# A change to a kernel

A Trainium2 kernel in raw Bass. Each change is traced through the code before it is run; then its result is given, and at the end why.

## The inputs

From the reference program:

~~~python
D_MODEL = 1024
BATCH = 1
SEQ = 256
DEPTH = 1
N_FOX_HEADS = 8
FOX_HEAD_DIM = 64
FOX_WIDTH = N_FOX_HEADS * FOX_HEAD_DIM
N_DIFF_HEADS = 4
DIFF_QK_DIM = 64
DIFF_V_DIM = 2 * DIFF_QK_DIM
DIFF_QK_WIDTH = N_DIFF_HEADS * 2 * DIFF_QK_DIM
DIFF_WIDTH = N_DIFF_HEADS * DIFF_V_DIM
MIX_WIDTH = FOX_WIDTH + DIFF_WIDTH
IN_SIZES = (FOX_WIDTH, FOX_WIDTH, FOX_WIDTH, N_FOX_HEADS,
            DIFF_QK_WIDTH, DIFF_QK_WIDTH, DIFF_WIDTH)
IN_WIDTH = sum(IN_SIZES)
IN_SPLITS = tuple(int(v) for v in np.cumsum(IN_SIZES)[:-1])
ROPE_THETA = 500000.0
ROPE_DIM = DIFF_QK_DIM // 4
D_FF = 2816
FFN_RESIDUAL_WEIGHT = 0.5
Q_BLOCK = 128
RMS_EPS = 1e-6
HG_HEADS = 8
HG_DK = 128
HG_DV = 128
HG_WIDTH = HG_HEADS * HG_DK
HG_CHUNK = 64
AT_HEADS = 8
AT_DH = 128
AT_WIDTH = AT_HEADS * AT_DH
MOBA_BLOCK = 256
MOBA_TOPK = 3
Q_CHUNK = 16
REL_BUCKETS = 32
REL_MAX_DIST = 128
D_FF_2 = -(-8 * D_MODEL // (3 * 256)) * 256
N_BRANCH = 2
NORM_EPS = 1e-6
IN_COLS = sum(IN_SIZES_2)
def setup_inputs(seed=0):
    out = dict(first_inputs(seed))
    for name, value in second_inputs(seed + 1).items():
        if name != "x":
            out[name + "_2"] = value
    return out
def setup_inputs(seed=0):
    import zlib
    import numpy as np
    out = dict(_drawn_inputs(seed))
    spreads = {}
    factors = {'ffn1_post_g': 3.858,
     'mix_post_g': 3.547,
     'fox_forget_b': 8.0,
     'diff_lambda_q1': 8.0,
     'diff_subln_g': 4.626,
     'ffn2_pre_g': 5.476,
     'ffn2_post_g': 7.928,
     'attn_norm_g_2': 5.625,
     'hg_out_norm_g_2': 8.0,
     'q_norm_g_2': 8.0,
     'k_norm_g_2': 8.0,
     'rel_bias_table_2': 5.003,
     'ffn_norm_g_2': 5.363}
    for name, (base, spread) in spreads.items():
        noise = np.random.default_rng([zlib.crc32(name.encode()), seed]).standard_normal(out[name].shape)
        drawn = base * np.exp(spread * noise) if base else spread * noise
        out[name] = __import__('jax').numpy.asarray(drawn.astype(out[name].dtype))
    for name, factor in factors.items():
        out[name] = (out[name] * factor).astype(out[name].dtype)
    return out
~~~

## The kernel

This version passes the check below. Parts that the changes do not touch are left out, as marked.

~~~python
from contextlib import ExitStack
import numpy as np
import concourse.bass as bass
from concourse import mybir
F32 = mybir.dt.float32
F32R = mybir.dt.float32r
BF16 = mybir.dt.bfloat16
U8 = mybir.dt.uint8
ALU = mybir.AluOpType
ACT = mybir.ActivationFunctionType
AX = mybir.AxisListType.X
P = 128
S = 256
TT = S // P
D = 1024
KT = D // P
D_FF = 2816
FC = 256
NC = D_FF // FC
BLK = 512
RING = 3
PIECE = 2048
# ... lines 23 to 25 left out
REL_BUCKETS, REL_MAX_DIST = 32, 128
# ... lines 27 to 31 left out
TOEP = 384
AUG = 64 + 2
FQ, FK, FV, DQ, DK, DV, MIX = (512 * n for n in range(7))
# ... lines 35 to 54 left out
C_END = 608
# ... lines 56 to 71 left out
G_TURN, G_QG, G_KG, G_GAM, G_END = 0, 72, 73, 74, 90
def constants():
    c = np.zeros((P, C_END), np.float32)
    row, col = np.arange(P)[:, None], np.arange(P)[None, :]
    c[:, C_ID:C_ID + P] = row == col
    c[:, C_TRI:C_TRI + P] = row <= col
    c[:, C_ONES:C_ONES + P] = 1.0
    c[:, C_MASK:C_MASK + P] = np.where(col > row, MASKED, 0.0)
    inv = np.float32(ROPE_THETA) ** (-np.arange(0, 16, 2, dtype=np.float32) / np.float32(16))
    ang = np.arange(S, dtype=np.float32)[:, None] * inv[None, :].astype(np.float32)
    for t in range(TT):
        c[:, C_COS + 8 * t:C_COS + 8 * t + 8] = np.cos(ang[t * P:(t + 1) * P])
        c[:, C_SIN + 8 * t:C_SIN + 8 * t + 8] = np.sin(ang[t * P:(t + 1) * P])
    c[:, C_SAME:C_SAME + HALF] = row % HALF == np.arange(HALF)[None, :]
    lv = np.zeros((P, N_RADIX, QN), np.float32)
    for r, m in enumerate(RADIX):
        for i, (at, n) in enumerate(((QX, 3 * m), (QY, 2 * m), (QZ, m))):
            of_block = (np.arange(n * HALF // (4 * m)) // n)[None, :]
            lv[:, r, at:at + of_block.size] = (row % HALF // (4 * m) == of_block) & (row // m % 4 == i)
    dist = 255 - np.arange(S)
    exact = REL_BUCKETS // 2
    nf = np.maximum(dist, 1).astype(np.float32)
    large = exact + (np.log(nf / exact) / np.log(REL_MAX_DIST / exact) * (REL_BUCKETS - exact)).astype(np.int32)
    bucket = np.where(dist < exact, dist, np.minimum(large, REL_BUCKETS - 1))
    hot = (np.arange(REL_BUCKETS)[:, None] == bucket[None, :]).astype(np.float32)
    return c, lv, hot
def per(ap, m):
# ... lines 99 to 105 stand in the diff
        def sem(name):
            return ctx.enter_context(nc.semaphore(name))
        level = sb("level", [P, N_RADIX, QN], U8)
        id16 = sb("id16", [P, P], BF16)
        mx = sb("mx", [P, 8])
        nmx = sb("nmx", [P, 8])
        x = sb("x", [P, TT, D])
        raw = sb("raw", [P, RING, PIECE])
        whi = sb("whi", [P, RING, PIECE], F32R)
        wlo = sb("wlo", [P, RING, PIECE], F32R)
        act_in = sb("act_in", [P, KT, 2, S], F32R)
        act_hi, act_lo = act_in[:, :, 0, :], act_in[:, :, 1, :]
        xs = sb("xs", [P, TT, D])
        tmp = sb("tmp", [P, 2, BLK])
        junk = sb("junk", [P, D], BF16)
        post = sb("post", [P, D])
        with nc.sbuf_tensor("proj_rounded", [P, TT, PROJ], F32R) as proj_rounded:
            pass
        proj = sb("proj", [P, TT, PROJ])
        with ExitStack() as ffn_part:
            sil, hid = (ffn_part.enter_context(nc.sbuf_tensor(n, [P, TT, FC], F32)) for n in ("sil", "hid"))
# ... lines 127 to 129 left out
        q_sb = sb("att_q", [P, 2, S])
        k_sb = sb("att_k", [P, 2, S])
        e_sb = sb("att_e", [P, 2, 3 * P])
        pT_sb = sb("att_pT", [P, 2, 3 * P])
        dec_sb = sb("att_dec", [P, 2, 3 * P])
        fixed = sb("fixed", [P, G_END + C_END])
# ... lines 136 to 147 stand in the diff
        lam = sb("lam", [P, 8])
        sums = sb("sums", [P, 62])
        post_ms = sb("post_ms", [P, TT])
        ms = sb("ms", [P, 32])
        rstd = sb("rstd", [P, 60])
        warm = sb("warm", [P, 5])
        den = sb("den", [P, 4])
        rden = sb("rden", [P, 12])
        acc = ctx.enter_context(nc.psum_tensor("acc", [P, TT, 2, BLK], F32))
        gu = ctx.enter_context(nc.psum_tensor("gu", [P, TT, BLK], F32))
        tp = ctx.enter_context(nc.psum_tensor("tp", [P, 2, BLK], F32))
        def block_banks(g):
            b = g - 6
            if b < 6:
                return [gu, acc[:, 0, :, :], acc[:, 1, :, :], acc[:, 0, :, :], tp, acc[:, 0, :, :]][g] if b < 0 else \
                    [gu, acc[:, 0, :, :], acc[:, 1, :, :]][b % 3]
            return [gu, tp][b % 2] if b < 14 else [acc[:, 0, :, :], tp][b % 2]
        def evac_n(g):
            return g + 1 - (4 if g > 7 else 0)
        def head_banks(n):
            return [acc[:, 1, :, :], gu, acc[:, 0, :, :], acc[:, 1, :, :], gu, acc[:, 0, :, :], acc[:, 1, :, :], tp][n]
# ... lines 169 to 176 left out
        part_in = [sem(f"part_in{i}") for i in range(4)]
        tile_turned, tile_hi, tile_lo = sem("tile_turned"), sem("tile_hi"), sem("tile_lo")
        part_hi, part_lo, warm_ready, fixed_in = sem("part_hi"), sem("part_lo"), sem("warm_ready"), sem("fixed_in")
        head_in, bias_parts_in, tail_in = sem("head_in"), sem("bias_parts_in"), sem("tail_in")
        raw_in = [sem(f"raw_in{s}") for s in range(RING)]
        hi_ready, lo_ready, piece_used = sem("hi_ready"), sem("lo_ready"), sem("piece_used")
        row_product, row_copied, row_padded = sem("row_product"), sem("row_copied"), sem("row_padded")
# ... lines 184 to 186 left out
        act_hi_ready, act_lo_ready = sem("act_hi_ready"), sem("act_lo_ready")
# ... lines 188 to 240 left out
        turned = acc[:, 1, :, :]
        def pair(p):
            return (1, 0, 2)[p // 4], p % 4
        def score_banks(p):
            return tp if p in (4, 6) else gu
# ... lines 246 to 249 left out
        def late_half(p, h):
            return gu[:, h, 0:S] if pair(p)[0] == 1 else late(p)[:, h * S:(h + 1) * S]
        def early_half(p, h):
            return gu[:, h, S:S + P] if pair(p)[0] == 1 else early(p)[:, h * P:(h + 1) * P]
        def late_both(p):
            return gu[:, :, 0:S] if pair(p)[0] == 1 else heads(late(p), 2)
        def early_both(p):
            return gu[:, :, S:S + P] if pair(p)[0] == 1 else heads(early(p), 2)
        def o_place(p, h, t):
            if pair(p)[0] == 0:
                return score_banks(p)[:, 1, S + (2 * h + t) * 64:S + (2 * h + t + 1) * 64]
            if pair(p)[0] == 1:
                return gu[:, 1 - t, 0:P]
            return gu[:, 0, (2 * h + t) * P:(2 * h + t + 1) * P]
        def wout_banks(b):
            return (acc[:, 0, :, :], tp)[b]
        def total(m, t, b):
            return wout_banks(b)[:, t, :] if m == 1 else acc[:, t, b, :]
# ... lines 268 to 290 left out
        fox_q, fox_k = ([heads(proj[:, t, at:at + 4 * S], 4) for at in (FOX_EVEN, FOX_ODD)] for t in range(TT))
        decay_rows = xs[0:8, 1, 0:S]
        def fill_bank(u, i):
            if u == T_WOUT:
                return (gu if i < 2 else acc[:, 1, :, :])[:, i % 2, :]
            return {T_FFN2: acc[:, 1, :, :], T_WHG: acc[:, 1, :, :], T_WOUT2: gu}.get(u, tp)[:, i % 2, :]
        def rows_joined(banks):
            return banks.rearrange("p two (a m) -> p a two m", m=64)
        def first_bank(i, a):
            return tp[:, a // 2, a % 2 * P:(a % 2 + 1) * P] if i else acc[:, a // 2, a % 2, 0:P]
        def first_place(i, a):
            t, h = FILLS[T_FFN1][i]
            return [x[:, 4 * h + a, t * P:(t + 1) * P] for x in (act_hi, act_lo)]
        def first_gain(i, a):
            at = G_TURN + 4 * FILLS[T_FFN1][i][1] + a
            return cols[:, at:at + 1]
        def scaled_n(f):
            return f - 1
        def turned_place(u, t, h):
# ... lines 310 to 315 left out
        gate, row = tmp[:, 0, :].rearrange("p (a n) -> p a n", a=2), tmp[:, 1, 0:S]
        turned_rstd, turned_hid = acc[:, 1, 0, 0:S], acc[:, 1, 1, :].rearrange("p (a n) -> p a n", a=2)
# ... lines 318 to 328 left out
        for name in ("pre0", "post0", "pre1", "diff", "post1", "pre2", "post2", "pre3", "moba_q", "moba_k", "hg",
# ... lines 330 to 332 left out
            elif name in ("moba_q", "moba_k"):
# ... lines 334 to 376 left out
        def _(sp):
            def load(k, r, parts):
                if k >= RING:
                    sp.wait_ge(lo_ready, k - RING + 1 + 3 * r)
                for dst, src in parts:
                    sp.dma_start(dst, src).then_inc(raw_in[k % RING], 16)
            def gate_up(f, k, r, c, j):
                dst = raw[:, k % RING, :].rearrange("p (k n) -> p k n", k=4)
                load(k, r, [(dst[:, :, w * FC:(w + 1) * FC],
                             m.rearrange("(k p) n -> p k n", p=P)[:, 4 * j:4 * j + 4, bass.ds(c * FC, FC)])
                            for w, m in enumerate((wg_d[f], wu_d[f]))])
            def gate_or_up(w, k, r, c):
                dst = raw[:, k % RING, :].rearrange("p (k n) -> p k n", k=KT)
                load(k, r, [(dst[:, 4 * a:4 * a + 4, :],
                             w.rearrange("(k p) n -> p k n", p=P)[:, 4 * a:4 * a + 4, bass.ds(c * FC, FC)])
                            for a in range(2)])
            def down(f, k, r, c):
                dst = raw[:, k % RING, :].rearrange("p (k n) -> p k n", k=2)
                load(k, r, [(dst[:, w, :], wd_d[f][bass.ds(c * FC + w * P, P), :]) for w in range(2)])
            def x_part(t, h):
                sp.dma_start(x[:, t, h * BLK:(h + 1) * BLK], x_d[t * P:(t + 1) * P, h * BLK:(h + 1) * BLK])\
# ... lines 398 to 404 stand in the diff
            def first_pieces():
                x_part(0, 0)
                half_piece(0, 0)
                x_part(1, 0)
                half_piece(0, 1)
                x_part(0, 1)
# ... lines 411 to 413 left out
            def ffn(f, n0):
# ... lines 415 to 419 left out
                gate_or_up(wg_d[f], n0 + 2, 0, 1)
                if f == 0:
                    sp.dma_start(fixed[:, G_END + P:], fixed_d[:, G_END + P:]).then_inc(fixed_in, 16)
                gate_or_up(wu_d[f], n0 + 3, 0, 1)
                down(f, n0 + 4, 0, 0)
                with sp.Fori(2, NC - 1) as c:
                    gate_or_up(wg_d[f], n0 + 5, c - 2, c)
                    down(f, n0 + 6, c - 2, c - 1)
                    gate_or_up(wu_d[f], n0 + 7, c - 2, c)
# ... lines 429 to 433 left out
            def wide(w, k, r, col, j):
                dst = raw[:, k % RING, :].rearrange("p (k n) -> p k n", k=4)
                src = w.rearrange("(k p) n -> p k n", p=P)
                load(k, r, [(dst[:, 2 * a:2 * a + 2, :], src[:, 4 * j + 2 * a:4 * j + 2 * a + 2, bass.ds(col, BLK)])
                            for a in range(2)])
            def two_blocks(w, n0, order):
                for n, (b, j) in enumerate(order):
# ... lines 441 to 445 left out
            def post_gain(m):
# ... lines 447 to 450 left out
                sp.dma_start(post[:, :], post_d[m:m + 1, :].to_broadcast([P, D])).then_inc(post_in, 16)
            ffn(0, N_FFN1)
            post_gain(0)
            for n, group in enumerate(WIN_GROUPS):
# ... lines 455 to 464 left out
            for n in range(HG_PIECES):
                gate_or_up(win2_d, N_WIN2 + 4 + n, 0, (HF if n < 4 else HQ) // FC + n % 4)
# ... lines 467 to 472 left out
            for t in range(TT):
                for b in range(2):
                    for c in range(2 if t and b else 1):
                        sp.wait_ge(x_half, bank_n(4, t, b) + c)
                        at = slice(b * BLK + c * S, b * BLK + (c + 1) * S) if t and b else slice(b * BLK, (b + 1) * BLK)
                        sp.dma_start(out_d[t * P:(t + 1) * P, at], x[:, t, at]).then_inc(out_in, 16)
            sp.wait_ge(out_in, 16 * (2 * TT + 1))
        @block.tensor
        def _(pe):
# ... lines 482 to 513 left out
            def turn_by_rows(banks, a, src):
                for n in range(2):
                    at = slice(64 * n, 64 * n + 64)
                    mm = pe.transpose(banks[:, n, 64 * a:64 * a + 64], src[at, :], idn[at, at])
                return mm
            def fill(u, i, src):
# ... lines 520 to 523 left out
                for a in range(4):
                    mm = pe.transpose(fill_bank(u, i)[:, a * P:(a + 1) * P], src(t, 4 * h + a), idn)
                mm.then_inc(turn_full, 1)
            def fills(u, src, *which):
                for i in which:
                    fill(u, i, src)
# ... lines 530 to 536 left out
            def warm_up(n):
                for _ in range(n):
                    pe.matmul(gu[:, 1, :], junk[:, 0:P], junk[:, 0:BLK], start=True, stop=True)
            def first_block():
                u = T_FFN1
                def turn(i):
                    t, h = FILLS[u][i]
                    pe.wait_ge(x_in[2 * t + h], 16)
                    if i >= 2:
                        fill(u, i, from_x)
# ... lines 547 to 553 stand in the diff
                    w_hi, w_lo = (w.rearrange("p (k n) -> p k n", k=4)[:, a, :] for w in split_weights(j))
                    hi, lo = (place[:, a, :] for place in turned_place(u, t, j))
                    pe.matmul(gu[:, t, :], hi, w_hi, start=j == 0 and a == 0, stop=False)
                    pe.matmul(gu[:, t, :], lo, w_hi, start=False, stop=False)
                    if rests is not None:
                        pe.wait_ge(*rests)
                    return pe.matmul(gu[:, t, :], hi, w_lo, start=False, stop=j == 1 and a == 3)
                pe.wait_ge(warm_ready, 1)
                warm_up(7)
# ... lines 563 to 570 stand in the diff
                    product(0, 0, a, rests=(part_lo, 1 + a))
                    if a == 0:
# ... lines 573 to 579 stand in the diff
                pe.wait_ge(part_hi, 3)
                product(0, 0, 2, rests=(part_lo, 3))
                pe.wait_ge(hi_ready, 1)
                product(0, 0, 3, rests=(lo_ready, 1))
                filled(u, 2)
                product(0, 1, 2)
# ... lines 586 to 618 left out
            def ffn(f, n0, u_next):
# ... lines 620 to 626 left out
                def turn_last(t):
                    pe.wait_ge(h_ready, h0 + 2 * NC - 1 + t)
                    for a in range(2):
                        mm = pe.transpose(gu[:, t, a * P:(a + 1) * P], hid[:, t, a * P:(a + 1) * P], idn)
# ... lines 631 to 650 left out
                def down(k, r, hT, first, t, ends=False):
# ... lines 652 to 654 left out
                    for a in range(2):
                        for b in range(2):
                            mm = three(acc[:, t, b, :], *hT(a, t), w_hi[:, a, b * BLK:(b + 1) * BLK],
# ... lines 658 to 661 left out
                def last_down(k, t):
# ... lines 663 to 665 left out
                    for b in range(2):
                        if t and b and u_next is None:
                            for c in range(2):
                                at = slice(b * BLK + c * S, b * BLK + (c + 1) * S)
                                for a in range(2):
                                    mm = three(gu[:, c, 0:S], *of_last(a, t), w_hi[:, a, at], w_lo[:, a, at],
# ... lines 672 to 674 left out
                        for a in range(2):
                            mm = three(acc[:, t, b, :], *of_last(a, t), w_hi[:, a, b * BLK:(b + 1) * BLK],
# ... lines 677 to 685 left out
                features(n0 + 2, 0, tp)
                turn_rstd()
                turn_hidden()
                features(n0 + 3, 0, gu)
# ... lines 690 to 693 left out
                with pe.Fori(2, NC - 1) as c:
                    pe.wait_ge(gate_sum, s0 + 2 * (c - 1))
                    features(n0 + 5, c - 2, tp)
# ... lines 697 to 700 left out
                    features(n0 + 7, c - 2, gu)
                k = n0 + 3 * NC - 4
                pe.wait_ge(gate_sum, s0 + 2 * (NC - 2))
                half(k, 0, tp, 0, 0)
                half(k + 1, 0, tp, 1, 0).then_inc(gu_first, 1)
                half(k, 0, tp, 0, 1)
                half(k + 1, 0, tp, 1, 1)
# ... lines 708 to 725 left out
            def scores(p):
# ... lines 727 to 733 left out
                elif p in (5, 6, 7):
# ... lines 735 to 739 left out
                if kind == 1:
# ... lines 741 to 748 left out
                    for h in range(2):
                        mm = pe.matmul(heads(gu[:, h, P:3 * P], 2), id16[:, :], both, start=False, stop=True,
# ... lines 751 to 768 left out
            def turn_weights(p):
# ... lines 770 to 776 left out
                if pair(p)[0] == 2:
                    for r, blocks in enumerate(((0, 1), (2,))):
# ... lines 779 to 790 left out
            def values(p):
# ... lines 792 to 794 left out
                for h in range(1 if kind == 1 else 2):
# ... lines 796 to 798 left out
                    if kind == 2:
                        o = gu[:, 0, h * S:(h + 1) * S]
# ... lines 801 to 980 left out
            pe.matmul(tp[:, 1, P:S], f[1], tri, start=False, stop=True).then_inc(decay_sum, 1)
# ... lines 982 to 1065 left out
            for b in range(2):
                for t in range(TT):
                    half(N_WOUT2 + b, 0, acc[:, :, b, :], 0, t, T_WOUT2)
# ... lines 1069 to 1072 left out
            for b in range(2):
                half(N_WOUT2 + 2 + b, 0, acc[:, :, b, :], 1, 0, T_WOUT2).then_inc(acc_bank, 1)
            half(N_WOUT2 + 2, 0, acc[:, :, 0, :], 1, 1, T_WOUT2)
            half(N_WOUT2 + 3, 0, acc[:, :, 1, :], 1, 1, T_WOUT2, tiles=[0])
            turn_x_half(T_FFN3, 0)
            half(N_WOUT2 + 3, 0, acc[:, :, 1, :], 1, 1, T_WOUT2, tiles=[1])
            turn_x_half(T_FFN3, 1)
            half(N_WOUT2 + 3, 0, acc[:, :, 1, :], 1, 1, T_WOUT2, tiles=[2, 3])
            start_block(T_FFN3, N_FFN3, gu)
            ffn(2, N_FFN3, None)
        @block.scalar
        def _(act):
            def hi(k, r=0):
# ... lines 1086 to 1088 left out
                elif k >= RING and k not in EXTRA:
                    act.wait_ge(piece_used, k - RING + 1 + 3 * r)
                act.activation(split_weights(k)[0], raw[:, k % RING, :], ACT.Copy).then_inc(hi_ready, 1)
            def fills(u, *which):
                if u in TURN_AFTER:
                    act.wait_ge(piece_used, TURN_AFTER[u])
                for i in which:
                    f = turn_n(u) + i
                    act.wait_ge(turn_scaled, scaled_n(f))
                    act.activation(turned_place(u, *FILLS[u][i])[0], heads(tmp[:, f % 2, :], 4), ACT.Copy)\
                       .then_inc(act_hi_ready, 1)
# ... lines 1100 to 1133 left out
            def ffn(f, n0, n1):
                h0, s0, t0 = 2 * f * NC, 2 * f * (NC - 2), f * (2 * NC - 1)
                def edge_silu(k, c, t):
# ... lines 1137 to 1142 left out
                    act.activation(sil[:, t, :], (tp if c else gu)[:, t, 0:FC], ACT.Silu, scale=rstd[:, t:t + 1])                       .then_inc(sil_ready, 1)
# ... lines 1144 to 1161 left out
                act.activation(row, turned_rstd, ACT.Copy).then_inc(rstd_row, 1)
# ... lines 1163 to 1186 left out
                for t in range(TT):
# ... lines 1188 to 1190 left out
                    act.activation(last_hT(act_hi, t), heads(gu[:, t, 0:S], 2), ACT.Copy).then_inc(hT_hi_ready, 1)
            def evac(g, used, dst):
                act.wait_ge(piece_used, used)
                src = block_banks(g)[:, 0, :]
                act.activation(dst, heads(src, 8) if len(dst.shape) == 3 else src, ACT.Copy, scale=rstd[:, 0:1])\
# ... lines 1196 to 1207 left out
            def q_out(p):
# ... lines 1209 to 1212 left out
                elif kind == 0:
# ... lines 1214 to 1219 left out
            def exps(p):
# ... lines 1221 to 1224 left out
                src = logits(p)
                if pair(p)[0]:
                    n = 4 * (p % 2)
                    for r, part in enumerate((late_half, early_half)):
                        cols = slice(S, 3 * P) if r else slice(0, S)
                        for h in range(2):
                            at = 2 * r + h
                            ins = act.activation(e_sb[:, h, cols], part(p, h) if p < 8 else src[:, h, cols], ACT.Exp,
# ... lines 1233 to 1248 left out
            def diff_and_fox():
# ... lines 1250 to 1255 left out
                def squares(i):
                    act.wait_ge(o_out, i + 1)
                    act.wait_ge(o_first, i + 1)
                    for t in range(TT):
                        src = proj[:, t, MIX + BLK + i * P:MIX + BLK + (i + 1) * P]
                        n = 2 * i + t
                        ins = act.activation(junk[:, n * P:(n + 1) * P], src, ACT.Square, accum_out=sums[:, 2 + n:3 + n])
# ... lines 1263 to 1306 left out
            def rounded_out(p):
                act.wait_ge(pv_done, p + 1)
                act.activation(attn_hi(p - 8), heads(gu[:, 0, :], 2), ACT.Copy).then_inc(attn_hi_ready, 1)
# ... lines 1310 to 1335 left out
            def load_table(n, function):
                act.activation(warm[:, n:n + 1], mhalf[:, 0:1], function)
            def first_hi(j, a, n):
                cut = slice(a * BLK, (a + n) * BLK)
                act.wait_ge(part_in[2 * j + a // 2], 32)
                act.activation(split_weights(j)[0][:, cut], raw[:, j, cut], ACT.Copy)\
                   .then_inc(hi_ready if a + n == 4 else part_hi, 1)
            def first_turned(i, *tiles):
                for a in tiles:
# ... lines 1345 to 1356 stand in the diff
            def first_setup():
                act.wait_ge(row_copied, 1)
                act.wait_ge(row_padded, 1)
                act.dma_start(row_d, proj[0:8, 0, 0:TOEP]).then_inc(row_out, 16)
# ... lines 1361 to 1376 stand in the diff
            fills(T_FFN1, 2)
            x_sums(0, 0)
            first_hi(1, 2, 2)
            fills(T_FFN1, 3)
            hi(2)
            ffn(0, N_FFN1, N_WIN)
            act.wait_ge(row_out, 16)
            act.dma_start(skew_d.rearrange("(p h n) -> p h n", p=P, h=8),
                          row_d.rearrange("(o h) n -> o h n", o=1).to_broadcast([P, 8, TOEP])).then_inc(rows_spread, 16)
# ... lines 1386 to 1414 left out
            act.activation(head_row, tp[:, 0, 0:S], ACT.Copy).then_inc(rstd_row, 1)
# ... lines 1416 to 1468 left out
            for t in range(TT):
                act.activation(attnT[0:HALF, 2 * t, :, HALF:P], heads(acc[t * HALF:(t + 1) * HALF, 0, 0, :], 8), ACT.Copy)\
# ... lines 1471 to 1480 left out
            act.activation(attnT[:, 1, :, :], heads(acc[:, 0, :, :].rearrange("p b n -> p (b n)"), 8), ACT.Copy)\
# ... lines 1482 to 1486 left out
            for t in range(TT):
                act.wait_ge(hg_o, t + 1)
                act.wait_ge(head_sums, head_n("moba_k", t))
                act.activation(xs[:, t, :], acc[:, t, :, :].rearrange("p b n -> p (b n)"), ACT.Square)\
# ... lines 1491 to 1523 left out
        def _(pool):
# ... lines 1525 to 1549 left out
            def ffn(f):
                h0, s0 = 2 * f * NC, 2 * f * (NC - 2)
                pool.wait_ge(rstd_row, rstd_rows(f))
                with pool.Fori(1, NC - 1) as c:
                    for a in range(2):
                        pool.wait_ge(gate_sum, s0 + 2 * c - 1 + a)
                        pool.tensor_tensor(gate[:, a, :], gate[:, a, :], row, ALU.mult).then_inc(gate_scaled, 1)
                        pool.wait_ge(sil_ready, h0 + 2 * c + 1 + a)
                        pool.tensor_tensor(sil[:, a, :], sil[:, a, :], row, ALU.mult).then_inc(sil_scaled, 1)
# ... lines 1559 to 1562 left out
            pool.wait_ge(part_in[3], 32)
# ... lines 1564 to 1566 left out
            pool.dma_start(rows[:, :], rows_d.to_broadcast([P, R_END])).then_inc(tail_in, 16)
            pool.dma_start(post[:, 0:N_RADIX * QN], level_d).then_inc(tail_in, 16)
# ... lines 1569 to 1590 left out
            pool.dma_start(bass.AP(tensor=row_d.tensor, offset=0, ap=[[S, 8], [1, S]]), decay_rows).then_inc(aug_out, 16)
            pool.wait_ge(aug_out, 16)
            for a, r in ((fox_q, 0), (fox_k, 1)):
                for h, at in ((0, 64), (1, 0)):
                    pool.dma_start(a[h][at + r:at + r + 1, :, :], bass.AP(tensor=row_d.tensor, offset=h * S, ap=[[8 * S, 1], [2 * S, 4], [1, S]]))                        .then_inc(aug_in, 16)
# ... lines 1596 to 1629 left out
            for t in range(TT):
                pool.dma_start(heads(proj[:, t, HI:HI + D], 8),
                             bass.AP(tensor=skew_d.tensor, offset=P - 1 + t * P,
# ... lines 1633 to 1637 left out
        def _(dve):
# ... lines 1639 to 1643 left out
            def lo(k, r=0):
                dve.wait_ge(hi_ready, k + 1 + 3 * r)
                w_hi, w_lo = split_weights(k)
                dve.tensor_tensor(w_lo, raw[:, k % RING, :], w_hi.bitcast(F32), ALU.subtract).then_inc(lo_ready, 1)
            def half_lo(k, b):
                dve.wait_ge(hi_ready, k + 1)
                w_hi, w_lo = (w[:, b * PIECE // 2:(b + 1) * PIECE // 2] for w in split_weights(k))
                ins = dve.tensor_tensor(w_lo, raw[:, k % RING, b * PIECE // 2:(b + 1) * PIECE // 2], w_hi.bitcast(F32),
# ... lines 1652 to 1662 left out
            def fill_rest(u, i):
                f = turn_n(u) + i
                dve.wait_ge(act_hi_ready, f + 1)
# ... lines 1666 to 1699 left out
            def residual(j, t, b):
                await_bank(dve, j, t, b)
                dve.tensor_tensor(columns(x, t, b), columns(x, t, b), acc[:, t, b, :], ALU.add).then_inc(x_half, 1)
# ... lines 1703 to 1727 left out
            def ffn(f, n0, n1):
# ... lines 1729 to 1737 left out
                def gate_parts(k, r, c, a):
# ... lines 1739 to 1742 left out
                    dve.tensor_reduce(gate[:, a, :], tp[:, a, :].rearrange("p (two n) -> p n two", two=2), AX, ALU.add)                       .then_inc(gate_sum, 1)
                def up_parts(k, r, c, a):
# ... lines 1745 to 1748 left out
                    dve.tensor_reduce(hid[:, a, :], gu[:, a, :].rearrange("p (two n) -> p n two", two=2), AX, ALU.add)                       .then_inc(up_sum, 1)
# ... lines 1750 to 1787 left out
                for t in range(TT):
                    dve.wait_ge(hT_hi_ready, t0 + 2 * NC - 2 + t)
                    dve.tensor_tensor(last_hT(act_lo, t), heads(gu[:, t, 0:S], 2), last_hT(act_hi, t).bitcast(F32),
                                      ALU.subtract).then_inc(hT_lo_ready, 1)
            def evac(g, used, dst):
                dve.wait_ge(piece_used, used)
                src = block_banks(g)[:, 1, :]
                dve.tensor_scalar(dst, heads(src, 8) if len(dst.shape) == 3 else src, rstd[:, 1:2], None, ALU.mult)\
# ... lines 1796 to 1808 left out
            def k_out(p):
# ... lines 1810 to 1813 left out
                elif kind == 0:
# ... lines 1815 to 1823 left out
            def maxima(p, late_found=False):
                dve.wait_ge(scores_done, p + 1)
                lt, el = late_both(p), early_both(p)
                if p >= 8:
                    if p >= 10:
                        dve.wait_ge(exp_done, p - 1)
                    i, dst = p - 8, logits(p)
                    b = [heads(proj[:, t, HI + i * S:HI + (i + 1) * S], 2) for t in range(TT)]
                    for t in range(TT):
                        dve.scalar_tensor_tensor(out=dst[:, :, t * P:(t + 1) * P], in0=lt[:, :, t * P:(t + 1) * P],
                                                 scalar=MOBA_SCALE, in1=b[t], op0=ALU.mult, op1=ALU.add)
                    dve.scalar_tensor_tensor(out=dst[:, :, S:3 * P], in0=el, scalar=MOBA_SCALE, in1=b[1],
                                             op0=ALU.mult, op1=ALU.add).then_inc(logits_ready, 1)
                    dve.wait_ge(logits_ready, i + 1)
                    lt, el = dst[:, :, 0:S], dst[:, :, S:3 * P]
# ... lines 1839 to 1893 left out
            def output(p):
                kind, i = pair(p)
                if kind == 2:
                    dve.wait_ge(attn_hi_ready, i + 1)
                    dve.tensor_tensor(attn_lo(i), heads(gu[:, 0, :], 2), attn_hi(i).bitcast(F32), ALU.subtract)\
# ... lines 1899 to 2015 left out
            def first_lo(j, a, n):
                cut = slice(a * BLK, (a + n) * BLK)
                if a + n == 4:
                    dve.wait_ge(hi_ready, j + 1)
                else:
                    dve.wait_ge(part_hi, a + 1 if j == 0 else 4)
                w_hi, w_lo = split_weights(j)
                dve.tensor_tensor(w_lo[:, cut], raw[:, j, cut], w_hi[:, cut].bitcast(F32), ALU.subtract)\
# ... lines 2024 to 2033 stand in the diff
                    ins.then_inc(act_lo_ready if a == 3 else tile_lo, 1)
            def first_setup():
                dve.wait_ge(tail_in, 16 * 3)
                dve.wait_ge(fixed_in, 16)
                dve.tensor_copy(id16[:, :], idn)
                dve.tensor_copy(mask16[:, :], mask)
                dve.tensor_copy(level[:, :, :].rearrange("p l n -> p (l n)"), post[:, 0:N_RADIX * QN])
                dve.wait_ge(act_setup, 1)
                dve.tensor_tensor(fgw_split[:, :, 1, :], fgw[:, :, :], fgw_split[:, :, 0, :].bitcast(F32), ALU.subtract)\
                   .then_inc(dve_setup, 1)
                g = cols[:, G_TURN + 8 * T_WOUT + 4:G_TURN + 8 * T_WOUT + 8]
                link(dve.tensor_scalar(g, g, 1.0 - LAM_INIT, None, ALU.mult))
# ... lines 2046 to 2056 stand in the diff
            first_lo(1, 0, 2)
            fill_rest(T_FFN1, 2)
            fill_scaled(T_FFN1, 3)
            first_lo(1, 2, 2)
            fill_rest(T_FFN1, 3)
            lo(2)
# ... lines 2063 to 2069 left out
            dve.tensor_copy(tmp[0:16, 1, 0:S], tp[0:16, 0, 0:S]).then_inc(gate_copied, 1)
# ... lines 2071 to 2082 left out
            for t in range(TT):
                ins = dve.scalar_tensor_tensor(out=lf[:, 2, t, :], in0=tp[:, 0, 16 * t + 8:16 * t + 16],
                                               scalar=rstd[:, t:t + 1], in1=rows[:, R_FB:R_FB + 8], op0=ALU.mult, op1=ALU.add)
            link(ins)
            for t in range(TT):
                ins = dve.scalar_tensor_tensor(out=lf[:, 1, t, :], in0=tp[:, 0, 16 * t:16 * t + 8],
# ... lines 2089 to 2103 left out
            for h in range(4, 11):
                after(N_WIN, 0, h)
                if h == 9:
                    dve.wait_ge(decay_sum, 1)
                    dve.tensor_copy(decay_rows, tp[0:8, 1, 0:S]).then_inc(aug_ready, 1)
# ... lines 2109 to 2120 left out
            def summed(i):
# ... lines 2122 to 2128 left out
                elif i >= 10:
# ... lines 2130 to 2202 left out
            def keep_diagonal(t):
                dve.wait_ge(hg_prod, t + 1)
                dve.tensor_tensor(heads(packed(t), 8), heads(acc[:, t, 0, :], 8),
                                  same.rearrange("p (o n) -> p o n", o=1).to_broadcast([P, 8, HALF]), ALU.mult)\
                   .then_inc(hg_copied, 1)
            def keep_four(r, t):
                m = RADIX[r]
                dve.wait_ge(hg_prod, product_n(r, t))
                found = acc[:, t, :, 0:4 * QN].rearrange("p b (four n) -> p b four n", four=4)
                to = packed(t).rearrange("p (b n) -> p b n", n=4 * m)
                for i, at in enumerate((QX, QY, QZ)):
# ... lines 2214 to 2267 left out
            for t in range(TT):
                dve.wait_ge(rstd_ready, norm_n("hg", t))
                dve.tensor_tensor(heads(proj[:, t, HQ:HQ + D], 8), heads(acc[:, t, :, :].rearrange("p b n -> p (b n)"), 8),
# ... lines 2271 to 2290 left out
            def merge_hg(b):
                dve.wait_ge(piece_used, N_WHG + 2 + 2 * b)
                dve.wait_ge(merge_gates, TT)
                for t in range(TT):
                    total, gate = (proj[:, t, col + b * BLK:col + (b + 1) * BLK] for col in (HI, G0))
                    dve.tensor_tensor(total, acc[:, t, b, :], gate, ALU.mult).then_inc(merged, 1)
            def merge_at(b):
# ... lines 2298 to 2300 left out
                link(dve.tensor_tensor(gate, (gu, tp)[b][:, :, :], gate, ALU.mult))
# ... lines 2302 to 2324 left out
            link(dve.tensor_tensor(last, last, acc[:, 1, 1, :], ALU.add))
            residual(4, 1, 0)
            dve.wait_ge(last_part, 1)
            dve.tensor_tensor(last[:, 0:S], last[:, 0:S], gu[:, 0, 0:S], ALU.add).then_inc(x_half, 1)
            dve.wait_ge(piece_used, N_END)
            dve.tensor_tensor(last[:, S:BLK], last[:, S:BLK], gu[:, 1, 0:S], ALU.add).then_inc(x_half, 1)
def kernel(**inputs):
    import concourse.bacc as bacc
    from concourse.bass_utils import run_bass_kernel_spmd
    def of(name, *shape):
        return np.ascontiguousarray(np.asarray(inputs[name]).reshape(shape))
    const, lv, hot_np = constants()
    one = np.ones((P, 8), np.float32)
    def by_feature(name):
        return of(name, KT, P).T
    def of_head(name, times):
        return np.repeat(of(name, P, 1), times, axis=1)
    packed_cols = np.concatenate([
# ... lines 2343 to 2345 left out
        by_feature("ffn_norm_g_2"), of("q_norm_g_2", P, 1), of("k_norm_g_2", P, 1),
        of("hg_lb_gamma_2", 2, KT, P).transpose(2, 0, 1).reshape(P, 16)], axis=1)
    packed_rows = np.concatenate([
        of(n, 1, 64) for n in ("diff_lambda_q1", "diff_lambda_k1", "diff_lambda_q2", "diff_lambda_k2")
    ] + [of("fox_forget_b", 1, 8)], axis=1)
    arrays = {"x": of("x", S, D)}
    for f, names in enumerate((("ffn1_w_gate", "ffn1_w_up", "ffn1_w_down"),
                               ("ffn2_w_gate", "ffn2_w_up", "ffn2_w_down"),
                               ("w_ffn_gate_2", "w_ffn_up_2", "w_ffn_down_2"))):
        for what, name in zip(("gate", "up"), names):
            arrays[f"{what}{f}"] = of(name, D, D_FF)
        arrays[f"down{f}"] = of(names[2], D_FF, D)
    arrays["w_in"] = of("w_in", D, 3080)
    arrays["w_out"] = of("w_out", D, D)
    arrays["w_in_2"] = of("w_in_2", D, PROJ)
    for name in ("w_branch_hg_2", "w_branch_attn_2", "w_out_2"):
        arrays[name] = of(name, D, D)
# ... lines 2363 to 2371 stand in the diff
    skew = nc.dram_tensor("skew", (P * 8 * TOEP,), F32, kind="Internal").ap()
# ... lines 2373 to 2379 stand in the diff
~~~

## The check

Each version is built for the chip and then run in the instruction-level simulator with its race detector on. The run must end, and the outputs must be finite and agree with the reference within bounds. A version can fail by a data race, a semaphore race, a deadlock, NaN or inf, wrong values, a read of memory that it has not written, or a refusal by the build. The simulator fills memory that was never written with NaN and refuses most reads of bytes that still belong to an earlier tile.

## Change 1, to the kernel above

~~~diff
--- before.py
+++ after.py
@@ -99,7 +99,7 @@
     n = ap.shape[1]
     return ap.rearrange("p (k o) -> p k o", o=1).to_broadcast([ap.shape[0], n, m])
 def build(nc, x_d, wg_d, wu_d, wd_d, win_d, wout_d, win2_d, whg_d, wat_d, wout2_d,
-          fixed_d, rows_d, post_d, rel_d, level_d, hot_d, out_d, row_d, skew_d):
+          fixed_d, rows_d, post_d, bias_parts_d, level_d, out_d, row_d, skew_d):
     with ExitStack() as ctx:
         def sb(name, shape, dt=F32):
             return ctx.enter_context(nc.sbuf_tensor(name, shape, dt))
@@ -136,12 +136,12 @@
         idn, cols, rest = fixed[:, 0:P], fixed[:, P:P + G_END], fixed[:, P + G_END:P + G_END + C_END - P]
         tri, ones, mask = (rest[:, C - P:C] for C in (C_TRI, C_ONES, C_MASK))
         same = rest[:, C_SAME - P:C_SAME - P + HALF]
-        hot = sb("hot", [REL_BUCKETS, S])
+        bias_parts = sb("bias_parts", [REL_BUCKETS, S + 8])
+        hot, rel = bias_parts[:, 0:S], bias_parts[:, S:S + 8]
         mask16 = sb("mask16", [P, P], BF16)
         fgw = sb("fgw", [P, KT, 8])
         fgw_split = sb("fgw_split", [P, KT, 2, 8], F32R)
         rows = sb("rows", [P, R_END])
-        rel = sb("rel", [REL_BUCKETS, 8])
         mhalf = sb("mhalf", [P, 32])
         lf = sb("lf", [P, 9, TT, 8])
         lb = sb("lb", [P, 8, 8])
@@ -398,7 +398,7 @@
                   .then_inc(x_in[2 * t + h], 16)
             def half_piece(j, a):
                 dst = raw[:, j, :].rearrange("p (k n) -> p k n", k=4)
-                for w, m in enumerate((wg_d[0], wu_d[0])):
+                for w, m in enumerate((wg_d[0], wu_d[0])[:2 if j or a else 1]):
                     sp.dma_start(dst[:, 2 * a:2 * a + 2, w * FC:(w + 1) * FC],
                                  m.rearrange("(k p) n -> p k n", p=P)[:, 4 * j + 2 * a:4 * j + 2 * a + 2, 0:FC])\
                       .then_inc(part_in[2 * j + a], 16)
@@ -547,7 +547,7 @@
                         return
                     for a in range(4):
                         mm = pe.transpose(first_bank(i, a), from_x(t, 4 * h + a), idn)
-                        if a < 3 and (i == 0 or a == 1):
+                        if a < 3:
                             mm.then_inc(tile_turned, 1)
                     mm.then_inc(turn_full, 1)
                 def product(j, t, a, rests=None):
@@ -563,8 +563,8 @@
                 pe.wait_ge(head_in, 16)
                 turn(0)
                 warm_up(3)
-                pe.wait_ge(bias_parts_in, 16 * 2)
-                pe.matmul(gu[0:8, 1, 0:S], rel[:, :], hot[:, :], start=True, stop=True).then_inc(row_product, 1)
+                pe.wait_ge(bias_parts_in, 16)
+                pe.matmul(gu[0:8, 1, 0:S], rel, hot, start=True, stop=True).then_inc(row_product, 1)
                 for a in range(2):
                     pe.wait_ge(tile_lo, 1 + a)
                     pe.wait_ge(part_hi, 1 + a)
@@ -573,7 +573,7 @@
                         turn(1)
                 pe.wait_ge(row_copied, 1)
                 for a in range(2):
-                    pe.wait_ge(tile_lo, 4 + a)
+                    pe.wait_ge(tile_lo, 3 + a)
                     product(0, 1, a)
                 turn(2)
                 filled(u, 1)
@@ -1345,12 +1345,9 @@
                     if a == 3 or i and a == 2:
                         act.wait_ge(turn_full, i + 1)
                     else:
-                        act.wait_ge(tile_turned, 4 if i else a + 1)
+                        act.wait_ge(tile_turned, 5 if i else a + 1)
                     ins = act.activation(first_place(i, a)[0], first_bank(i, a), ACT.Copy, scale=first_gain(i, a))
-                    if a == 3:
-                        ins.then_inc(act_hi_ready, 1)
-                    elif i == 0 or a == 1:
-                        ins.then_inc(tile_hi, 1)
+                    ins.then_inc(act_hi_ready if a == 3 else tile_hi, 1)
             def row_from_bank():
                 act.wait_ge(row_product, 1)
                 act.activation(proj[0:8, 0, 0:S], gu[0:8, 1, 0:S], ACT.Copy).then_inc(row_copied, 1)
@@ -1361,16 +1358,20 @@
                 act.wait_ge(tail_in, 16 * 3)
                 act.activation(fgw_split[:, :, 0, :], fgw[:, :, :], ACT.Copy).then_inc(act_setup, 1)
             act.dma_start(fixed[:, 0:G_END + P], fixed_d[:, 0:G_END + P]).then_inc(head_in, 16)
-            for dst, src in ((hot[:, :], hot_d), (rel[:, :], rel_d)):
-                act.dma_start(dst, src).then_inc(bias_parts_in, 16)
+            act.dma_start(raw[:, 0, :].rearrange("p (k n) -> p k n", k=4)[:, 0:2, FC:2 * FC],
+                          wu_d[0].rearrange("(k p) n -> p k n", p=P)[:, 0:2, 0:FC]).then_inc(part_in[0], 16)
+            act.dma_start(bias_parts[:, :], bias_parts_d).then_inc(bias_parts_in, 16)
             act.wait_ge(pool_step, 1)
             load_table(0, ACT.Silu)
-            first_turned(0, 0, 1, 2)
+            first_turned(0, 0)
             first_hi(0, 0, 1)
+            first_turned(0, 1)
+            first_hi(0, 1, 1)
+            first_turned(0, 2)
+            row_from_bank()
+            first_turned(1, 0, 1)
             first_turned(0, 3)
-            first_hi(0, 1, 1)
-            row_from_bank()
-            first_turned(1, 0, 1, 2, 3)
+            first_turned(1, 2, 3)
             first_hi(0, 2, 1)
             first_hi(0, 3, 1)
             first_hi(1, 0, 2)
@@ -2024,10 +2025,10 @@
                    .then_inc(lo_ready if a + n == 4 else part_lo, 1)
             def first_rest(i, *tiles):
                 for a in tiles:
-                    if a == 3 or i and a == 2:
+                    if a == 3:
                         dve.wait_ge(act_hi_ready, i + 1)
                     else:
-                        dve.wait_ge(tile_hi, 4 if i else a + 1)
+                        dve.wait_ge(tile_hi, 3 * i + a + 1)
                     hi, rest = first_place(i, a)
                     ins = dve.scalar_tensor_tensor(out=rest, in0=first_bank(i, a), scalar=first_gain(i, a),
                                                    in1=hi.bitcast(F32), op0=ALU.mult, op1=ALU.subtract)
@@ -2046,11 +2047,13 @@
             dve.memset(junk[:, 0:BLK], 0.0).then_inc(warm_ready, 1)
             dve.memset(lf[:, 5:9, :, :], 0.0)
             dve.memset(proj[0:8, 0, S:TOEP], MASKED).then_inc(row_padded, 1)
-            first_rest(0, 0, 1, 2)
+            first_rest(0, 0)
             first_lo(0, 0, 1)
-            first_rest(0, 3)
+            first_rest(0, 1)
             first_lo(0, 1, 1)
-            first_rest(1, 0, 1, 2, 3)
+            first_rest(1, 0, 1)
+            first_rest(0, 2, 3)
+            first_rest(1, 2, 3)
             first_lo(0, 2, 1)
             first_lo(0, 3, 1)
             fill_scaled(T_FFN1, 2)
@@ -2363,9 +2366,8 @@
     arrays["fixed"] = np.concatenate([const[:, 0:P], packed_cols, const[:, P:]], axis=1)
     arrays["packed_rows"] = np.ascontiguousarray(packed_rows)
     arrays["post_gains"] = np.concatenate([of(n, 1, D) for n in ("ffn1_post_g", "mix_post_g", "ffn2_post_g")], axis=0)
-    arrays["rel_table"] = of("rel_bias_table_2", REL_BUCKETS, 8)
+    arrays["bias_parts"] = np.concatenate([hot_np, of("rel_bias_table_2", REL_BUCKETS, 8)], axis=1)
     arrays["level_masks"] = lv.reshape(P, -1)
-    arrays["one_hot"] = hot_np
     nc = bacc.Bacc("TRN2", target_bir_lowering=False, num_devices=1)
     d = {n: nc.dram_tensor("in_" + n, a.shape, mybir.dt.from_np(a.dtype), kind="ExternalInput").ap() for n, a in arrays.items()}
     out = nc.dram_tensor("out", (S, D), F32, kind="ExternalOutput").ap()
@@ -2373,7 +2375,7 @@
     row = nc.dram_tensor("bias_rows", (8, TOEP), F32, kind="Internal").ap()
     build(nc, d["x"], [d[f"gate{f}"] for f in range(3)], [d[f"up{f}"] for f in range(3)],
           [d[f"down{f}"] for f in range(3)], d["w_in"], d["w_out"], d["w_in_2"], d["w_branch_hg_2"],
-          d["w_branch_attn_2"], d["w_out_2"], d["fixed"], d["packed_rows"], d["post_gains"], d["rel_table"],
-          d["level_masks"], d["one_hot"], out, row, skew)
+          d["w_branch_attn_2"], d["w_out_2"], d["fixed"], d["packed_rows"], d["post_gains"], d["bias_parts"],
+          d["level_masks"], out, row, skew)
     r = run_bass_kernel_spmd(nc, [{"in_" + n: a for n, a in arrays.items()}], core_ids=[0])
     return r.results[0]["out"].reshape(1, S, D)
~~~

### Trace

1. The diff in order.
 - The `build` signature and the host arrays replace `rel_d` and `hot_d` with one `bias_parts_d` of shape 32 x 264.
 - SBUF: `hot` and `rel` become slices of `bias_parts`.
 - SP: `half_piece(0, 0)` issues only the gate half. ACT issues the up half into `raw[:, 0]` and increments `part_in[0]`.
 - PE: `turn(1)` now increments `tile_turned` for a = 0, 1, 2. `bias_parts_in` is awaited at 16. The `tile_lo` waits become 3 and 4.
 - ACT: tiles 0 and 1 of i = 1 wait for `tile_turned` 5, every tile below 3 increments `tile_hi`, and the order of calls changes.
 - DVE: `first_rest` waits for `3 * i + a + 1`, and its calls are reordered.

2. Bias operand. `np.concatenate([hot_np, ...], axis=1)` gives 256 + 8 columns, matching `[REL_BUCKETS, S + 8]`. One ACT DMA fills it, +16, and PE waits for 16. `rel` is 32 x 8 and `hot` is 32 x 256, both on partitions 0 to 31, so the product still fits `gu[0:8, 1, 0:S]`. Space per partition is 1056 bytes both before and after.

3. Is the first weight piece complete at its wait? `(wg_d[0], wu_d[0])[:2 if j or a else 1]` leaves only gate for j = 0, a = 0, adding 16. ACT adds 16 with `raw[:, 0, :]` viewed as four rows, rows 0:2, columns FC:2*FC, from `wu_d[0]` rows 0:2, columns 0:FC. That is the removed transfer's destination and source. `first_hi(0, 0, 1)` waits for 32, the sum of both, so neither partial count can pass it.

4. PE counts. Turn 0 brings `tile_turned` to 1, 2, 3 and `turn_full` to 1. Turn 1 gives 4, 5, 6 and `turn_full` 2. ACT waits for 1, 2, 3 on turn 0. Tiles 0 and 1 of turn 1 both wait for 5. `first_bank(1, a)` is `tp[:, a // 2, ...]`, so tiles 0 and 1 share tp bank 0 and both are written by count 5. Tiles 2 and 3 share bank 1 and wait for `turn_full` 2. PE against ACT is therefore separated by bank.

5. Could the new order deadlock?
 - ACT: (0,0), hi 0, (0,1), hi 1, (0,2), row, (1,0), (1,1), (0,3), (1,2), (1,3).
 - PE: turn 0, row product, product(0,0,0) after `tile_lo` 1, `part_hi` 1 and `part_lo` 1, then turn 1, then product(0,0,1).
 - DVE supplies `tile_lo` 1 and `part_lo` 1 from rest(0,0) and lo(0,0), before anything that needs turn 1.
 - Row copying needs only the row product, which precedes the first product on PE.
 - Turn 1 follows product(0,0,0) and then releases ACT's (1,0). product(0,0,1) needs `tile_lo` 2 and `part_lo` 2, which come from rest(0,1) and lo(0,1).
 No cycle appears.

6. `tile_lo` runs (0,0) 1, (0,1) 2, (1,0) 3, (1,1) 4, (0,2) 5, (1,2) 6. product(0,1,0) waits for 3 and product(0,1,1) for 4, exactly their tiles. Then `turn(2)` writes tp bank 0 through `fill_bank`. `tile_lo` 4 already means that DVE has finished (1,1), which itself waited for `tile_hi` 5, so both readers of that bank are done. product(0,0,2) follows `filled(u, 1)`, whose body is left out, while its count of rests follows (0,2) in DVE order.

7. `tile_hi` runs (0,0) 1, (0,1) 2, (0,2) 3, (1,0) 4, (1,1) 5, (1,2) 6. The DVE formula gives 1, 2, 3, 4, 5, 6 for the same tiles. Tiles 3 use `act_hi_ready` 1 and 2, incremented in that order. Each `hi` operand is thus written before it is read.

8. Does the finer wait also keep ACT and DVE out of one bank? DVE's (1,0) reads `in0=first_bank(1, 0)`, tp bank 0 columns 0:128, once `tile_hi` is 4. That count comes from ACT's (1,0). ACT's next instruction is (1,1), which reads tp bank 0 columns 128:256 and has no wait on DVE: its `tile_turned` 5 was already met by (1,0). DVE's (1,0) has no wait for ACT's (1,1), which would be `tile_hi` 5. The two reads cover the same bank and all quadrants, with nothing ordering them.

9. The old lines closed this. `tile_hi` 4 was then incremented only after (1,1), because of `elif i == 0 or a == 1`, and DVE waited for 4 for both tiles. Tile 2 waited for `act_hi_ready` 2, after ACT's (1,3). Those orderings are removed.

10. The second place repeats it in bank 1. ACT's (1,2) raises `tile_hi` to 6, and DVE's (1,2) may read tp bank 1 while ACT's (1,3) reads columns 128:256 there. DVE first performs (0,2) and (0,3), and the latter waits for `act_hi_ready` 1, which precedes ACT's (1,2). So (1,3) is not ordered against it either.

11. Is a read beside a read harmless? The Trainium skill's page on PSUM says that ScalarE and VectorE touching one bank and quadrant at once collide, reads against reads included and at disjoint columns too, and that readers mostly get wrong data. For turn 0 the four tiles sit in four separate acc banks, so the same pipelining is safe there.

12. Other bank neighbours: product(0,0) writes gu bank 0 while ACT's row copy reads gu bank 1, and product(0,1) waits for `row_copied`. These are separate.

13. Weighing: data, counts and progress hold on the printed lines. The one fault found is the unordered ACT and DVE reads of tp bank 0, met first, and then of bank 1. The values would be right if the two reads never overlapped, and whether the detector counts two reads is the remaining doubt. The forecast is a PSUM bank conflict.

Verdict before the run: it fails with a data race (chance of passing: 34 in 100).

### Result

The version failed with a data race.

~~~text
PsumBankConflict: PSUM bank conflict (core 0): DVE READ(tp) and the earlier Activation READ(tp) both use PSUM bank 6, partitions 0-31, and nothing orders them: the earlier instruction is Activation instruction #12 and engine DVE is only synchronized with Activation instructions through #11.
Prior Instruction I-4205 : ACT Activation wait:S[tile_turned]>=5 out=[dt.float32r@act_in_set+640:[[4096, 128], [1, 128]]] in=[dt.float32@tp_set+128:[[1024, 128], [1, 128]], 0, dt.float32@fixed_set+129:[[698, 128], [1, 1]], 0] func=ActivationFunctionType.Copy  update:S[tile_hi]++1
Current Instruction I-5512 : DVE TensorScalarPtr wait:S[tile_hi]>=4 out=[dt.float32r@act_in_set+384:[[4096, 128], [1, 128]]] in=[dt.float32@tp_set:[[1024, 128], [1, 128]], dt.float32@fixed_set+128:[[698, 128], [1, 1]], dt.float32@act_in_set+128:[[4096, 128], [1, 128]]] op0=AluOpType.mult reverse0=False op1=AluOpType.subtract reverse1=False apply_transpose=False is_tensor_scalar_addr=False is_scalar_tensor_tensor=True is_tensor_tensor_scan=False negate_second_output=False  update:S[tile_lo]++1
~~~

## Trying a fix

Step 8 found this: I-5512, DVE's tile (1,0), starts at `tile_hi` 4 beside I-4205, ACT's (1,1), on `tp` bank 6. DVE needs count 5 for tiles 0 and 1 of turn 1. Step 10's bank needs `act_hi_ready` 2 before tile (1,2).

~~~diff
--- before.py
+++ after.py
@@ -2026,8 +2026,8 @@
             def first_rest(i, *tiles):
                 for a in tiles:
-                    if a == 3:
+                    if a == 3 or i and a == 2:
                         dve.wait_ge(act_hi_ready, i + 1)
                     else:
-                        dve.wait_ge(tile_hi, 3 * i + a + 1)
+                        dve.wait_ge(tile_hi, 5 if i else a + 1)
                     hi, rest = first_place(i, a)
                     ins = dve.scalar_tensor_tensor(out=rest, in0=first_bank(i, a), scalar=first_gain(i, a),
~~~

`tile_hi` 5 comes from ACT's (1,1) and `act_hi_ready` 2 from its (1,3), so ACT has finished each `tp` bank before DVE reads it. The later waits bring no cycle: ACT reaches both instructions after turn 1, which needs only `warm_ready` and the first rest and weight parts from DVE, all ahead of these waits. The order of `tile_lo` stays. What remains is a second fault in the left-out waits or in `part_in[0]`, now raised from two queues; that seems unlikely. Chance of passing: 87 in 100.

The patched version passed the check.

The run confirms that the two waits close the conflict in the simulator; the patched version was not run on a chip. They cure the fault, giving up DVE's start on tiles (1,0) and (1,2) while ACT still works on the neighbour; the rest of the change stays. The `act_hi_ready` wait for bank 1 was not tested alone, since the failing run stopped at bank 0. The forecast's worry about `part_in[0]` did not show. The bank that the try calls `tp` bank 6 is PSUM bank 6, which is bank 0 of `tp` in the trace's count.

## Why change 1 failed

The deciding rule is the Trainium skill's page on PSUM: two engines in one bank and quadrant at once collide, reads against reads included. Before the change, `elif i == 0 or a == 1` withheld the fourth `tile_hi` until ACT had read both tiles of the bank, and tile 2 waited for `act_hi_ready`. A chip would be harmed where the reads overlap, with mostly wrong data for readers (not run).

The trace in hindsight. The forecast was right, and step 8 decided it. The result settles step 13's doubt "whether the detector counts two reads": it does. Step 10's second conflict, in tp bank 1, was not reached by the failing run; the patched version orders it as well, by `act_hi_ready` 2. Step 6 rested partly on the left-out body of `filled`.

To carry over. When a semaphore count is split into finer ones, check whether what each count now frees shares a PSUM bank and a 32-partition quadrant with what the first engine has still to touch. If it does, the two engines' accesses there must be ordered, reads against reads included and whatever their columns.
